# A change to a kernel

A Trainium2 kernel in Tile for eight cores. Each change is traced through the code before it is run; then its result is given, and at the end why.

## The inputs

From the reference program:

~~~python
D_MODEL = 1024
BATCH = 1
SEQ = 1024
DEPTH = 2
N_META = 16
EPS = 1e-6
SSD_D_INNER = 2 * D_MODEL
SSD_HEAD_DIM = 64
SSD_HEADS = SSD_D_INNER // SSD_HEAD_DIM
SSD_GROUPS = 8
SSD_HPG = SSD_HEADS // SSD_GROUPS
SSD_STATE = 128
SSD_CONV = 4
SSD_CHUNK = 128
SSD_CONV_DIM = SSD_D_INNER + 2 * SSD_GROUPS * SSD_STATE
SSD_IN_DIM = SSD_D_INNER + SSD_CONV_DIM + SSD_HEADS
MLA_HEADS = 16
MLA_NOPE = 64
MLA_ROPE = 32
MLA_V = 64
MLA_QK = MLA_NOPE + MLA_ROPE
MLA_Q_RANK = 384
MLA_KV_RANK = 256
MLA_IN_DIM = MLA_Q_RANK + MLA_KV_RANK + MLA_ROPE
ROPE_THETA = 10000.0
ATTN_BLOCK = 128
D_FF = 4 * D_MODEL
N_SSD_LAYERS = (DEPTH + 1) // 2
N_MLA_LAYERS = DEPTH // 2
kernel_name = "hybrid_ssd_mla_meta_trunk"
_drawn_inputs = setup_float32
def setup_float32(seed: int = 0) -> dict:
    key = jax.random.key(0)
    ks = jax.random.split(key, 24)
    f32 = jnp.float32
    def nrm(k, shape, fan_in):
        return jax.random.normal(k, shape, f32) * (fan_in ** -0.5)
    def gain(k, shape):
        return 1.0 + 0.02 * jax.random.normal(k, shape, f32)
    ns, nm = N_SSD_LAYERS, N_MLA_LAYERS
    dt0 = jnp.exp(jax.random.uniform(ks[7], (ns, SSD_HEADS), f32, np.log(1e-3), np.log(1e-1)))
    return {
        "x": jax.random.normal(ks[0], (BATCH, SEQ, D_MODEL), f32),
        "meta_tokens": jax.random.normal(ks[1], (N_META, D_MODEL), f32),
        "ln_mix": gain(ks[2], (DEPTH, D_MODEL)),
        "ln_mlp": gain(ks[3], (DEPTH, D_MODEL)),
        "ssd_w_in": nrm(ks[4], (ns, D_MODEL, SSD_IN_DIM), D_MODEL),
        "ssd_conv_w": nrm(ks[5], (ns, SSD_CONV, SSD_CONV_DIM), SSD_CONV),
        "ssd_conv_b": 0.02 * jax.random.normal(ks[6], (ns, SSD_CONV_DIM), f32),
        "ssd_dt_bias": dt0 + jnp.log(-jnp.expm1(-dt0)),
        "ssd_a_log": jnp.log(jax.random.uniform(ks[8], (ns, SSD_HEADS), f32, 1.0, 16.0)),
        "ssd_d": 1.0 + 0.1 * jax.random.normal(ks[9], (ns, SSD_HEADS), f32),
        "ssd_norm": gain(ks[10], (ns, SSD_D_INNER)),
        "ssd_w_out": nrm(ks[11], (ns, SSD_D_INNER, D_MODEL), SSD_D_INNER),
        "mla_w_in": nrm(ks[12], (nm, D_MODEL, MLA_IN_DIM), D_MODEL),
        "mla_q_a_norm": gain(ks[13], (nm, MLA_Q_RANK)),
        "mla_w_q_b": nrm(ks[14], (nm, MLA_Q_RANK, MLA_HEADS * MLA_QK), MLA_Q_RANK),
        "mla_kv_a_norm": gain(ks[15], (nm, MLA_KV_RANK)),
        "mla_w_kv_b": nrm(ks[16], (nm, MLA_KV_RANK, MLA_HEADS * (MLA_NOPE + MLA_V)), MLA_KV_RANK),
        "mla_q_norm": gain(ks[17], (nm, MLA_QK)),
        "mla_k_norm": gain(ks[18], (nm, MLA_QK)),
        "mla_w_out": nrm(ks[19], (nm, MLA_HEADS * MLA_V, D_MODEL), MLA_HEADS * MLA_V),
        "mlp_w_up": nrm(ks[20], (DEPTH, D_MODEL, D_FF), D_MODEL),
        "mlp_w_down": nrm(ks[21], (DEPTH, D_FF, D_MODEL), D_FF),
    }
def setup_float32(seed=0):
    import zlib
    import numpy as np
    out = dict(_drawn_inputs(seed))
    spreads = {}
    factors = {'ln_mlp': 2.932,
     'ssd_norm': 3.664,
     'mla_q_a_norm': 8.0,
     'mla_kv_a_norm': 8.0,
     'mla_q_norm': 8.0,
     'mla_k_norm': 8.0}
    for name, (base, spread) in spreads.items():
        noise = np.random.default_rng([zlib.crc32(name.encode()), seed]).standard_normal(out[name].shape)
        drawn = base * np.exp(spread * noise) if base else spread * noise
        out[name] = __import__('jax').numpy.asarray(drawn.astype(out[name].dtype))
    for name, factor in factors.items():
        out[name] = (out[name] * factor).astype(out[name].dtype)
    return out
def setup_inputs():
    return {k: jnp.asarray(v).astype(jnp.bfloat16) for k, v in setup_float32(0).items()}
~~~

## The kernel

This version passes the check below. Parts that the changes do not touch are left out, as marked.

~~~python
import numpy as np
import ml_dtypes
from concourse import mybir, bass
AF = mybir.ActivationFunctionType
OP = mybir.AluOpType
AX = mybir.AxisListType
BF = mybir.dt.bfloat16
F32 = mybir.dt.float32
FH = mybir.dt.float16
SCL = 2.0 ** -6
# ... lines 11 to 19 stand in the diff
def _consts():
    i = np.arange(128)
    ident = np.eye(128)
    U = (i[:, None] <= i[None, :]) * 1.0
    SL = (i[:, None] > i[None, :]) * 1.0
    ones = np.ones((128, 128))
    mT = np.where(i[:, None] > i[None, :], NEG, 0.0)
    mN = mT.T.copy()
    blk = np.kron(np.eye(2), np.ones((64, 64)))
# ... lines 29 to 37 left out
    pack = np.concatenate([ident, U, SL, ones, mT, mN, blk, sel, ss], axis=1)
# ... lines 39 to 43 left out
    tq = np.concatenate([c32, c32, s32, s32], 0)[:, 16:]
# ... lines 45 to 53 left out
    return (pack.astype(ml_dtypes.bfloat16), ident.astype(np.float32),
            np.ascontiguousarray(tq).astype(np.float16), tk.astype(np.float32), hsel.astype(np.float16))
def kernel(tc, ins, outs):
    nc = tc.nc
    pe, dve, act, pool_e, sp = nc.tensor, nc.vector, nc.scalar, nc.gpsimd, nc.sync
    def dbg(name, ap):
        if DBG is None:
            return
        d = nc.dram_tensor("dbg_" + name, list(ap.shape), ap.dtype, kind="Internal")
        nc.sync.dma_start(out=d[tuple(slice(None) for _ in ap.shape)], in_=ap)
        DBG.append("dbg_" + name)
    pid_s = sp.partition_id()
    cpack, cident, ctq, ctk, chsel = _consts()
    d_pack = nc.inline_tensor(cpack, name="cpack")
# ... lines 68 to 72 left out
    PIECES = [(0, 272, [0, 1, 2]), (272, 256, [3, 4]), (528, 256, [5, 6]), (784, 256, [7, 8])]
    from contextlib import ExitStack
    es = ExitStack()
    with es:
        per = es.enter_context(tc.sbuf_pool(name="per", bufs=1))
        wp = es.enter_context(tc.sbuf_pool(name="wp", bufs=NW))
        ps = es.enter_context(tc.psum_pool(name="ps", bufs=8))
        def bank(dt=F32):
            if dt == F32:
                return ps.tile([128, 512], F32, name="bk", tag="bk")
            return ps.tile([128, 1024], dt, name="bkb", tag="bk")
        pack = per.tile([128, 9, 128], BF, name="pack")
        identf = per.tile([128, 128], F32, name="identf")
        identh = per.tile([128, 128], FH, name="identh")
        eps2 = per.tile([128, 1], F32, name="eps2")
        epsc = per.tile([128, 1], F32, name="epsc")
# ... lines 89 to 95 stand in the diff
        wkv = per.tile([128, 2, 256], BF, name="wkv")
        wqn = per.tile([128, 3, 128], BF, name="wqn")
        wkn = per.tile([128, 2, 128], BF, name="wkn")
        tkl = per.tile([64, 130], F32, name="tkl")
        tq = per.tile([128, 1024], FH, name="tq")
        gaA = per.tile([128, 8, 2, 66], FH, name="gaA")
        gaB = per.tile([128, 8, 2, 64], FH, name="gaB")
        ident, U, SL, ones, mT, mN, blk, sel, ssm = [pack[:, i, :] for i in range(9)]
# ... lines 104 to 107 left out
        wo0, wo1 = ins["ssd_w_out"][0], ins["mla_w_out"][0]
# ... lines 109 to 111 left out
        for l in range(2):
# ... lines 113 to 115 left out
            for m in range(8):
                wl.append(rows(ins["mlp_w_up"][l], 0, 512 * m))
            for half in range(2):
                for kk in range(4):
                    wl.append(rows(ins["mlp_w_down"][l], 8 * kk, 512 * half))
        wt = []
        extra = []
        wpx = es.enter_context(tc.sbuf_pool(name="wpx", bufs=NX, side="right"))
# ... lines 124 to 126 left out
        cap = [20]
        gate_on = []
        def pred(j):
            if j in EXTRA:
                mine, n = [i for i in range(j) if i in EXTRA], NX
            else:
                mine, n = [i for i in range(j) if i not in EXTRA], NW
            return mine[-n] if len(mine) >= n else -1
        def prefetch(now):
            while len(wt) < min(cap[0], len(wl)):
                j = len(wt)
                if pred(j) >= now or (j in EXTRA and not extra):
                    return
                if j in EXTRA:
# ... lines 141 to 143 left out
                d = sp.dma_start(out=t[:, :, :], in_=wl[j])
                for g in gate_on:
                    tc.add_manual_dep(d.ins, g.ins.name, mybir.DependencyInfo(mybir.DependencyClass.Sync, mybir.DependencyReason.DATA), reason="exchange first")
                if j >= 20:
                    tc.add_manual_dep(d.ins, wd[j - 2].ins.name, mybir.DependencyInfo(mybir.DependencyClass.Sync, mybir.DependencyReason.DATA), reason="short queue")
                wd.append(d)
                wt.append(t)
        def gated(g, upto, now):
            gate_on.append(g)
            cap[0] = upto
            prefetch(now)
            gate_on.clear()
# ... lines 156 to 163 left out
        with s1:
            sb = s1.enter_context(tc.sbuf_pool(name="ssd", bufs=1))
            sx = ExitStack()
            win = wide(BF)[:, 0:4096].rearrange("p (k f) -> p k f", k=8)
            hA, hB = [wide(FH)[:, 0:4096].rearrange("p (s a n) -> p s a n", s=8, a=8) for u in range(2)]
            wide4 = wide(BF)
            winz = wide4[:, 0:2048].rearrange("p (k f) -> p k f", k=8)
            dg = wide4[:, 2048:4096].rearrange("p (i f) -> p i f", i=16)
            raw = wide(FH)[:, 0:4172].rearrange("p (m t) -> p m t", m=4)
            extra.append(True)
            hS = sb.tile([128, 8, 146], FH, name="hS")
            hsel = sb.tile([64, 4], FH, name="hsel")
            hp = sx.enter_context(tc.sbuf_pool(name="hp", bufs=1))
            wdt = hp.tile([128, 8, 32], BF, name="wdt")
            w3 = ins["ssd_w_in"][0].rearrange("(k p) f -> p k f", p=128)
            xo = [hp.tile([66 - 2 * u, 1024], BF, name=f"xo{u}") for u in range(2)]
            La = sb.tile([128, 8, 512], FH, name="La")
            L0 = sb.tile([16, 4, 16], FH, name="L0")
            Ea = sb.tile([128, 8, 512], FH, name="Ea")
            act.preload_act_table_set("natural_log_exp_and_others")
            prA = sb.tile([16, 128], BF, name="prA")
            par3 = sb.tile([128, 12], BF, name="par3")
            act.dma_start(out=pack[:, 0, :], in_=d_pack[:, 0:128])
            act.dma_start(out=prA[:], in_=ins["ln_mix"].rearrange("l (k p) -> (l k) p", p=128))
            sp.dma_start(out=xo[0][0:64, :], in_=ins["x"][0, bass.ds(pid_s * 64, 64), :])
# ... lines 189 to 201 stand in the diff
            dve.memset(epsc[:], EPS)
            dve.memset(eps2[:], EPS * SCL * SCL)
            dve.memset(raw[:, :, 0:3], 0.0)
            ld = sp.dma_start
            cb, cw = ins["ssd_conv_b"][0], ins["ssd_conv_w"][0]
            for m, off in enumerate([pid_s * 256, pid_s * 256 + 128, pid_s * 128 + 2048, pid_s * 128 + 3072]):
                ld(out=prB[6 + 4 * m:10 + 4 * m, :], in_=cw[:, bass.ds(off, 128)])
            ld(out=prB[0:2, :], in_=ins["ssd_norm"][0, bass.ds(pid_s * 256, 256)].rearrange("(k p) -> k p", p=128))
            ld(out=prB[2:4, :], in_=cb[bass.ds(pid_s * 256, 256)].rearrange("(k p) -> k p", p=128))
            ld(out=prB[4:5, :], in_=cb[bass.ds(pid_s * 128 + 2048, 128)].rearrange("(k p) -> k p", p=128))
            ld(out=prB[5:6, :], in_=cb[bass.ds(pid_s * 128 + 3072, 128)].rearrange("(k p) -> k p", p=128))
            dve.tensor_copy(out=identh[:], in_=ident)
            ta = bank(BF)
            pe.transpose(ta[:, 0:16], prA[:], ident[0:16, 0:16])
            dve.tensor_copy(out=parf[:, 0:16], in_=ta[:, 0:16])
            dtx = sb.tile([128, 36], F32, name="dtx")
            dve.memset(dtx[:], -100.0)
            aneg = sb.tile([128, 4], F32, name="aneg")
# ... lines 220 to 223 left out
            gn = parf[:, 0:8].unsqueeze(2)
            bd = bank()
            for u in range(2):
                n = 66 - 2 * u
                x = xo[u]
                junk = hp.tile([66, 1024], BF, name="junk", tag="junk", bufs=2)
                act.activation(out=junk[:n, 0:512], in_=x[:, 0:512], func=AF.Square, accum_out=ss[:n, 2 * u:2 * u + 1])
                dve.scalar_tensor_tensor(out=junk[:n, 512:1024], in0=x[:, 512:1024], scalar=1.0, in1=x[:, 512:1024], op0=OP.mult, op1=OP.mult,
                                         accum_out=ss[:n, 2 * u + 1:2 * u + 2])
                r = hp.tile([66, 1], F32, name=f"r{u}")
                dve.tensor_tensor(out=r[:n], in0=ss[:n, 2 * u:2 * u + 1], in1=ss[:n, 2 * u + 1:2 * u + 2], op=OP.add)
                act.activation(out=r[:n], in_=r[:n], func=AF.Ln, scale=1.0 / 1024, bias=epsc[:n])
                act.activation(out=r[:n], in_=r[:n], func=AF.Exp, scale=-0.5)
                x2 = hp.tile([66, 1024], FH, name="x2", tag="x2", bufs=2)
                dve.tensor_scalar(out=x2[:n], in0=x[:], scalar1=r[:n], scalar2=None, op0=OP.mult)
# ... lines 239 to 242 left out
                dve.tensor_tensor(out=hg_[u][:], in0=tv[:, :, 0:64], in1=gn.to_broadcast([128, 8, 64]), op=OP.mult)
                if u == 0:
                    hm = hs[:, 0:16].rearrange("p (k n) -> p k n", k=8)
                    dve.tensor_tensor(out=hm, in0=tv[:, :, 64:66], in1=gn.to_broadcast([128, 8, 2]), op=OP.mult)
# ... lines 247 to 271 left out
            pool_e.dma_start(out=prC[19:21, :], in_=ins["mla_kv_a_norm"][0].rearrange("(k p) -> k p", p=128))
            qn, kn_ = ins["mla_q_norm"], ins["mla_k_norm"]
            for r, g, segs in ((21, qn, [(0, 0, 64), (64, 0, 64)]), (22, kn_, [(0, 0, 64), (64, 0, 64)]),
                               (23, qn, [(0, 64, 32), (32, 64, 32), (64, 80, 16), (80, 64, 16), (96, 80, 16), (112, 64, 16)]),
                               (24, kn_, [(0, 64, 32), (32, 80, 16), (48, 64, 16)])):
                for d0, s0, n in segs:
                    pool_e.dma_start(out=prC[r:r + 1, d0:d0 + n], in_=g[0:1, s0:s0 + n])
            sx.close()
            rc_ = s1.enter_context(tc.sbuf_pool(name="rec", bufs=1))
            wk = s1.enter_context(tc.sbuf_pool(name="wk", bufs=4))
            dtm = sb.tile([64, 8, 2], FH, name="dtm")
            dta = sb.tile([128, 36], F32, name="dta")
            dtT = sb.tile([128, 36], F32, name="dtT")
            adt = sb.tile([128, 36], FH, name="adt")
            lnd = sb.tile([128, 36], F32, name="lnd")
            nb = sb.tile([128, 36], F32, name="nb")
            ex = sb.tile([128, 2, 36], F32, name="ex")
            dtd = sb.tile([128, 36], F32, name="dtd")
            act.activation(out=aneg[:], in_=par3[:, 4:8], func=AF.Exp)
            def dtpath():
                dtb = bank()
                bb = par3[:, 0:4]
# ... lines 294 to 302 left out
                dve.tensor_tensor(out=dtx[0:16, 0:4], in0=dtb[0:16, 0:4], in1=bb[0:16, :], op=OP.add)
                dve.tensor_tensor(out=v3(dtx, 1), in0=v3(dtb, 1), in1=bb.unsqueeze(1).to_broadcast([128, 8, 4]), op=OP.add)
                act.activation(out=dta[:], in_=dtx[:], func=AF.Abs)
                act.activation(out=dta[:], in_=dta[:], func=AF.Exp, scale=-1.0)
                act.activation(out=dta[:], in_=dta[:], func=AF.Ln, bias=1.0)
                dve.scalar_tensor_tensor(out=dtT[:], in0=dtx[:], scalar=0.0, in1=dta[:], op0=OP.max, op1=OP.add)
                dve.scalar_tensor_tensor(out=v3(adt, 0), in0=v3(dtT, 0), scalar=-1.0, in1=aneg[:].unsqueeze(1).to_broadcast([128, 9, 4]), op0=OP.mult, op1=OP.mult)
                dve.tensor_scalar(out=lnd[:], in0=dtT[:], scalar1=1e-37, scalar2=None, op0=OP.max)
                act.activation(out=lnd[:], in_=lnd[:], func=AF.Ln)
            def cums():
                ab = bank()
                av = ab[:, 0:108].rearrange("p (a c) -> p a c", a=3)
                for i, mat in enumerate((U, SL, ones)):
                    pe.matmul(av[:, i, :], lhsT=mat, rhs=adt[:], start=True, stop=True)
# ... lines 317 to 334 stand in the diff
            def after(a, b):
                tc.add_manual_dep(a.ins, b.ins.name, mybir.DependencyInfo(mybir.DependencyClass.NoSync, mybir.DependencyReason.DATA), reason="tables")
            def own(u, p, k):
                s0 = 4 * (p % 2)
                return (hA, hB)[u][:, s0:s0 + 4, k, :]
            def inproj(p, m):
                b = bank()
                bv = b[:, 0:256].rearrange("p (s n) -> p s n", s=4)
                for k in range(8):
                    mm = pe.matmul(bv, lhsT=win[:, k, 128 * m:128 * m + 128], rhs=own(p // 2, p, k), start=(k == 0), stop=(k == 7))
                if p == 0 and m == 2:
                    gate_on.append(mm)
                t0 = 19 + 256 * p
                dve.tensor_copy(out=raw[:, m, t0:t0 + 256], in_=b[:, 0:256])
            def inproj_meta():
                b = bank()
                for m in range(4):
                    bv = b[:, 16 * m:16 * m + 16].rearrange("p (s n) -> p s n", s=8)
                    for k in range(8):
                        pe.matmul(bv, lhsT=win[:, k, 128 * m:128 * m + 128], rhs=hS[:, :, 2 * k:2 * k + 2], start=(k == 0), stop=(k == 7), skip_group_check=True)
                dve.tensor_copy(out=raw[:, :, 3:19], in_=b[:, 0:64].rearrange("p (m t) -> p m t", m=4))
            def conv(p, m):
                t0, N, _ = PIECES[p]
                b2 = bank()
                for q in range(4):
                    pe.matmul(b2[:, :N], lhsT=dg[:, 4 * m + q, :], rhs=raw[:, m, t0 + q:t0 + q + N], start=(q == 0), stop=(q == 3))
                a = act.activation(out=xbc[:, m, t0:t0 + N], in_=b2[:, :N], func=AF.Silu, bias=parf[:, 39 + m:40 + m])
                after(a, state["exp"])
                state["silu"] = a
            def gate(p, h):
                t0, N, _ = PIECES[p]
# ... lines 366 to 371 left out
                bv = b[:, N - 256:N].rearrange("p (s n) -> p s n", s=4)
                for k in range(8):
                    pe.matmul(bv, lhsT=winz[:, k, 128 * h:128 * h + 128], rhs=own(u, p, k), start=(k == 0), stop=(k == 7), skip_group_check=True)
                a = act.activation(out=sz[:, h, t0:t0 + N], in_=b[:, :N], func=AF.Silu)
                after(a, state["exp"])
                state["silu"] = a
            def lv(c):
                return L0[:] if c == 0 else La[:, c - 1, :].rearrange("p (j l) -> p j l", j=4)
            def decay(c):
# ... lines 381 to 386 left out
                if c > 0:
                    act.activation(out=Ea[:, c - 1, :], in_=A[:], func=AF.Exp)
                pe.matmul(Av[:L, :, :L], lhsT=ident[:L, :L], rhs=mT[:L, :L].unsqueeze(1).to_broadcast([L, 4, L]),
                          start=False, stop=True, skip_group_check=True)
                Lv = lv(c)
                for j in range(4):
                    state["exp"] = act.activation(out=Lv[:L, j, :L], in_=Av[:L, j, :L], func=AF.Exp, bias=nb[:L, 4 * c + j:4 * c + j + 1])
            def late_loads():
                def hold(d):
                    tc.add_manual_dep(d.ins, gate_on[0].ins.name, mybir.DependencyInfo(mybir.DependencyClass.Sync, mybir.DependencyReason.DATA), reason="exchange first")
# ... lines 397 to 403 stand in the diff
                hold(sp.dma_start(out=tq[:], in_=d_tq[:, :]))
                hold(sp.dma_start(out=identf[:], in_=d_ident[:, :]))
# ... lines 406 to 416 stand in the diff
                if i == 5:
                    cums()
                if i >= 6 and i - 6 < 9:
# ... lines 420 to 437 stand in the diff
            def front(c):
                t0, L = CH[c]
                tp = bank(FH)
                for m in range(3):
                    pe.transpose(tp[:L, 128 * m:128 * m + 128], xbc[:, m, t0:t0 + L], identh[:])
                cbS = bank()
                pe.matmul(cbS[:L, 0:L], lhsT=xbc[:, 2, t0:t0 + L], rhs=xbc[:, 3, t0:t0 + L], start=True, stop=True)
                CEv = None
                if c > 0:
                    CEv = Ea[:, c - 1, :].rearrange("p (j l) -> p j l", j=4)
                    pool_e.tensor_tensor(out=CEv, in0=xbc[:, 3, t0:t0 + L].unsqueeze(1).to_broadcast([128, 4, L]),
                                         in1=CEv, op=OP.mult)
                xB = wk.tile([128, 384], FH, name="xB", tag="xB")
                act.activation(out=xB[:L], in_=tp[:L, 0:384], func=AF.Copy)
                xde = wk.tile([128, 256], FH, name="xde", tag="xde")
                if c < 8:
                    (dve if c % 2 else pool_e).tensor_tensor(out=xde[:L].rearrange("p (j f) -> p j f", j=4), in0=xB[:L, 0:256].rearrange("p (j f) -> p j f", j=4),
                                         in1=dtd[:L, 4 * c:4 * c + 4].unsqueeze(2).to_broadcast([L, 4, 64]), op=OP.mult)
                M = wk.tile([128, 512], FH, name="M", tag="M")
                Mv = M[:].rearrange("p (j l) -> p j l", j=4)
                dve.tensor_tensor(out=Mv[:L, :, :L], in0=cbS[:L, 0:L].unsqueeze(1).to_broadcast([L, 4, L]),
                                  in1=lv(c)[:L, :, :L], op=OP.mult)
                fr[c] = (xB, xde, Mv, CEv)
            def update(c):
                t0, L = CH[c]
                xB, xde, Mv, CEv = fr[c]
                S = bank()
                pe.matmul(S[:, 0:256], lhsT=xB[:L, 256:384], rhs=xde[:L], start=True, stop=True)
                stb = wk.tile([128, 256], FH, name="stb", tag="stb")
                if c == 0:
                    dve.tensor_copy(out=stb[:], in_=S[:, 0:256])
                else:
                    dve.tensor_tensor(out=stb[:], in0=S[:, 0:256], in1=stt["t"][:], op=OP.add)
                if c < 7:
                    t = wk.tile([128, 256], F32, name="std", tag="std")
                    pool_e.tensor_tensor(out=t[:].rearrange("p (j f) -> p j f", j=4), in0=stb[:].rearrange("p (j f) -> p j f", j=4),
                                         in1=ex[:, 1, 4 * c + 4:4 * c + 8].unsqueeze(2).to_broadcast([128, 4, 64]), op=OP.mult)
                    stt["t"] = t
                stt[c] = stb
            def out_y(c):
# ... lines 478 to 481 left out
                for h in range(2):
                    pe.matmul(yv[:, h, :], lhsT=dD[:, h, :], rhs=xbc[:, h, t0:t0 + L], start=(h == 0), stop=False, skip_group_check=True)
                for j in range(4):
                    h, jj = j // 2, j % 2
                    r = slice(64 * jj, 64 * jj + 64)
                    pe.matmul(yv[r, h, :], lhsT=xB[:L, 64 * j:64 * j + 64], rhs=Mv[:L, j, :L], start=False, stop=(c == 0), skip_group_check=True)
                    if c > 0:
                        pe.matmul(yv[r, h, :], lhsT=stt[c - 1][:, 64 * j:64 * j + 64], rhs=CEv[:, j, :], start=False, stop=True, skip_group_check=True)
                dve.tensor_tensor(out=gT[:, :, t0:t0 + L], in0=yv, in1=sz[:, :, t0:t0 + L], op=OP.mult)
                p = 0 if c < 3 else (c - 1) // 2
                if c in (0, 3, 5, 7):
                    sqp_[p] = wk.tile([128, 2, 272], BF, name="sqg", tag="sqg", bufs=2)
                o = t0 - PIECES[p][0]
# ... lines 495 to 509 stand in the diff
                                                 scalar=parf[:, 37 + h:38 + h],
                                                 in1=rg[:, s0 - t0:s0 - t0 + n].rearrange("p (s t) -> p s t", s=ns), op0=OP.mult, op1=OP.mult)
                    if t0 == 0:
                        put(gnA[:, :, h, 0:2], 0, 16, 8)
                        put(gnA[:, 0:4, h, 2:66], 16, 256, 4)
                    elif t0 == 272:
                        put(gnA[:, 4:8, h, 2:66], t0, 256, 4)
                    elif t0 == 528:
                        put(gnB[:, 0:4, h, :], t0, 256, 4)
                    else:
                        put(gnB[:, 4:8, h, :], t0, 256, 4)
# ... lines 521 to 523 left out
                    cc.remote_dma_broadcast_einops(dst[:], src[:], remote_sem=recv, rearrange="R p S h n -> S p R h n")
                    cc.wait_inc(recv, 16, acquire=[dst[:]])
            def late_params():
                tb = bank(BF)
                pe.transpose(tb[:, 0:26][:, 0:25], prC[:], ident[0:25, 0:25])
                dve.tensor_copy(out=parf[:, 16:37], in_=tb[:, 0:21])
# ... lines 530 to 537 stand in the diff
            front(0)
# ... lines 539 to 572 stand in the diff
            b = bank()
            for k in range(8):
                pe.matmul(b[:, :N], lhsT=ones, rhs=sqt[:, k, n0:n0 + N], start=(k == 0), stop=(k == 7))
            lg = mw.tile([128, 130], F32, name="lg", tag="lg")
            act.activation(out=lg[:, :N], in_=b[:, :N], func=AF.Ln, scale=SCL * SCL / 1024, bias=eps2[:])
            return lg
        hg = mp.tile([128, 8, 130], FH, name="hg", tag="hg", bufs=2)
        sqt = mp.tile([128, 8, 130], BF, name="sqt", tag="sqt", bufs=2)
        ws = take(4)
        bks = [bank() for _ in range(3)]
        for ga_, n0, nn in ((gaA, 0, 66), (gaB, 66, 64)):
            for m in range(8):
                o = (m % 3) * 130 + n0
                for k in range(16):
# ... lines 587 to 593 stand in the diff
            dve.tensor_tensor(out=hres[:, m, :], in0=b, in1=hres[:, m, :], op=OP.add)
            act.activation(out=hg[:, m, :], in_=hres[:, m, :], func=AF.Copy, scale=gsc[:, 16 + m:17 + m])
            act.activation(out=sqt[:, m, :], in_=hres[:, m, :], func=AF.Square)
        dbg("h1", hres[:])
        lg = log_ms(sqt, 0, 130)
        r2 = mp.tile([128, 130], F32, name="r2")
        act.activation(out=r2[:], in_=lg[:], func=AF.Exp, scale=-1.0)
        aT = mp.tile([128, 32, 130], FH, name="aT", tag="aT")
        for m in range(32):
# ... lines 603 to 609 left out
            if m - m0 == 2 or m == 31:
# ... lines 611 to 614 left out
                dve.tensor_tensor(out=aT[:, m0:m0 + n, :], in0=rv_, in1=rv_, op=OP.mult)
        hg1 = mp.tile([128, 8, 130], FH, name="hg1", tag="hg", bufs=2)
        sq1 = mp.tile([128, 8, 130], BF, name="sq1", tag="sqt", bufs=2)
        HALF = ((0, 66), (66, 64))
        cap[0] = 22
        ws = take(8)
        def down0(u):
            n0, nn = HALF[u]
            for m in range(8):
# ... lines 624 to 628 left out
                c = slice(n0, n0 + nn)
                dve.tensor_tensor(out=t[:, :nn], in0=b[:, :nn], in1=r2[:, c], op=OP.mult)
                dve.tensor_tensor(out=hres[:, m, c], in0=t[:, :nn], in1=hres[:, m, c], op=OP.add)
                act.activation(out=hg1[:, m, c], in_=hres[:, m, c], func=AF.Copy, scale=gsc[:, 8 + m:9 + m])
                act.activation(out=sq1[:, m, c], in_=hres[:, m, c], func=AF.Square)
        s2 = ExitStack()
# ... lines 635 to 641 stand in the diff
            vA = at.tile([128, 9, 128], FH, name="vA")
            pool_e.memset(vA[:, 8, :], 0.0)
            latl = [at.tile([128, 6, HALF[u][1]], FH, name=f"latl{u}") for u in range(2)]
            latg = [at.tile([128, 8, 6, HALF[u][1]], FH, name=f"latg{u}") for u in range(2)]
            for u in range(2):
                pool_e.memset(latl[u][:, 2, :], 0.0)
            def latents(u):
                n0, N = HALF[u]
                c = slice(n0, n0 + N)
                lgh = log_ms(sq1, n0, N)
                e1 = aw.tile([128, 66], F32, name="e1", tag="e1")
                act.activation(out=e1[:, :N], in_=lgh[:, :N], func=AF.Exp)
                dve.tensor_scalar(out=e1[:, :N], in0=e1[:, :N], scalar1=EPS, scalar2=None, op0=OP.mult)
                r1h = aw.tile([64, 66], F32, name="r1h", tag="r1h")
                act.activation(out=r1h[:, :N], in_=lgh[0:64, :N], func=AF.Exp, scale=-0.5)
                b = bank()
                us = []
                for i, m in enumerate((5, 3, 4, 0, 1, 2)):
                    v = b[:, i * N:(i + 1) * N]
                    for k in range(8):
                        lw = wmla[:, k, 128 * m:128 * m + 128] if m < 5 else wpe[:, k, :]
# ... lines 663 to 665 left out
                kt = aw.tile([64, 66], F32, name="kt", tag="kt")
                dve.tensor_tensor(out=kt[:, :N], in0=us[0][0:64], in1=tkl[:, c], op=OP.mult)
                dve.tensor_tensor(out=L[32:64, 2, :], in0=us[0][0:32], in1=r1h[0:32, :N], op=OP.mult)
                kr = aw.tile([32, 66], F32, name="kr", tag="kr")
                dve.tensor_tensor(out=kr[:, :N], in0=kt[0:32, :N], in1=kt[32:64, :N], op=OP.add)
                dve.tensor_tensor(out=L[0:32, 2, :], in0=kr[:, :N], in1=r1h[0:32, :N], op=OP.mult)
                dve.tensor_copy(out=L[64:96, 2, :], in_=L[0:32, 2, :])
                sql = aw.tile([128, 5, 66], BF, name="sql", tag="sql")
                act.activation(out=sql[:, 0:2, :N], in_=b[:, N:3 * N].rearrange("p (a n) -> p a n", a=2), func=AF.Square)
                act.activation(out=sql[:, 2:5, :N], in_=b[:, 3 * N:6 * N].rearrange("p (a n) -> p a n", a=3), func=AF.Square)
                bs = bank()
                vs = aw.tile([128, 2, 66], F32, name="vs", tag="vs")
                for j, (i0, n, d) in enumerate(((0, 2, 256), (2, 3, 384))):
                    for i in range(n):
                        pe.matmul(bs[:, j * N:(j + 1) * N], lhsT=ones, rhs=sql[:, i0 + i, :N], start=(i == 0), stop=(i == n - 1))
                    dve.scalar_tensor_tensor(out=vs[:, j, :N], in0=bs[:, j * N:(j + 1) * N], scalar=1.0 / d, in1=e1[:, :N], op0=OP.mult, op1=OP.add)
                act.activation(out=vs[:, :, :N], in_=vs[:, :, :N], func=AF.Ln)
                act.activation(out=vs[:, :, :N], in_=vs[:, :, :N], func=AF.Exp, scale=-0.5)
                for j, slots in enumerate((((0, 1, 35), (1, 2, 36)), ((3, 3, 32), (4, 4, 33), (5, 5, 34)))):
                    for sl, i, g in slots:
                        dve.scalar_tensor_tensor(out=L[:, sl, :], in0=us[i], scalar=parf[:, g:g + 1], in1=vs[:, j, :N], op0=OP.mult, op1=OP.mult)
# ... lines 687 to 708 left out
            def do_k(piece):
                t0, N = ((0, 272), (272, 256), (528, 512))[piece]
# ... lines 711 to 731 left out
            def do_v(half):
                bv = bank()
                for i in range(4):
                    for j in range(2):
                        for k in range(2):
                            pe.matmul(bv[64 * j:64 * j + 64, i * 128:(i + 1) * 128], lhsT=latg[half][:, 2 * i + j, k, 2 - 2 * half:66 - 2 * half],
                                      rhs=wkvv[:, k, :, 64:128], start=(k == 0), stop=(k == 1), skip_group_check=True)
                act.activation(out=vA[:, 4 * half:4 * half + 4, :], in_=bv[:].rearrange("p (a f) -> p a f", a=4), func=AF.Copy)
            def do_vm():
# ... lines 741 to 743 left out
                for k in range(2):
                    pe.matmul(bv[0:16, 0:128], lhsT=latm[:, k, :], rhs=wkvv[:, k, :, 64:128], start=(k == 0), stop=(k == 1))
                act.activation(out=vA[0:16, 8, :], in_=bv[0:16, 0:128], func=AF.Copy)
            def do_q(Q):
                T = slice(Q * 512, Q * 512 + 512)
                bn, bp = bank(), bank()
                for (b, lw) in ((bp, wqpe), (bn, wqn)):
# ... lines 751 to 753 left out
                tt = aw.tile([128, 512], FH, name="tt", tag="tt")
                dve.tensor_tensor(out=tt[:], in0=bp[:], in1=tq[:, T], op=OP.mult)
                sqp = aw.tile([128, 512], BF, name="sqp", tag="sqe")
                act.activation(out=sqp[0:64, :], in_=bp[0:64, :], func=AF.Square)
                sqn = aw.tile([128, 512], BF, name="sqn", tag="sqk")
                act.activation(out=sqn[:], in_=bn[:], func=AF.Square)
                dve.tensor_scalar(out=qH[0][0:64, T], in0=bn[0:64, :], scalar1=gqs[0:64], scalar2=None, op0=OP.mult)
                act.activation(out=qH[1][0:64, T], in_=bn[64:128, :], func=AF.Copy, scale=gqs[64:128])
# ... lines 762 to 764 left out
                act.activation(out=qH[1][64:96, T], in_=br[64:96, :], func=AF.Copy)
                b = bank()
                for d in range(4):
                    c = slice(128 * d, 128 * d + 128)
                    pe.matmul(b[:, 2 * d:2 * d + 2], lhsT=sqn[:, c], rhs=blk[:, 0:128:64], start=True, stop=False)
                    pe.matmul(b[:, 2 * d:2 * d + 2], lhsT=sqp[0:64, c], rhs=sel[0:64, 0:128:64], start=False, stop=True)
                r = rq[:, 4 * Q:4 * Q + 4, :].rearrange("p a b -> p (a b)")
                act.activation(out=r, in_=b[:, 0:8], func=AF.Ln, scale=1.0 / 96, bias=epsc[:])
                act.activation(out=r, in_=r, func=AF.Exp, scale=-0.5)
                dve.tensor_scalar(out=r, in0=r, scalar1=float(16 * 96 ** -0.5), scalar2=None, op0=OP.mult)
                return qmm
# ... lines 776 to 785 stand in the diff
                pieces = [(p0, min(512, nk - p0)) for p0 in range(0, nk, 512)]
                npc = len(pieces)
                mp_ = aw.tile([128, 4], F32, name="mp_", tag="mp_", bufs=6)
                sm = aw.tile([128, 4], F32, name="sm", tag="sm", bufs=6)
                bs = []
                for pi, (p0, n) in enumerate(pieces):
# ... lines 792 to 795 left out
                    if has:
                        pe.matmul(b[:, d0 - p0:d1 - p0], lhsT=ident, rhs=mN[:, d0 - dp:d1 - dp], start=True, stop=False, skip_group_check=True)
# ... lines 798 to 807 left out
                dve.tensor_tensor(out=nm, in0=nm, in1=rqc, op=OP.mult)
                for pi, (p0, n) in enumerate(pieces):
                    act.activation(out=P[:, p0:p0 + n], in_=bs[pi][:, :n], func=AF.Exp, bias=nm, scale=rqc, accum_out=sm[:, pi:pi + 1])
                un[(i, h)] = [P, sm, npc]
            def ptrans(i, h):
                P, sm, npc = un[(i, h)]
                PT = aw.tile([128, 9, 128], FH, name="PT", tag="PT")
                nb = i + 2
                for b0 in range(0, nb, 8):
                    n = min(8, nb - b0)
                    t = bank(FH)
                    for j in range(n):
                        x = b0 + j
                        c0 = (128 if i == 0 else 256) if x == i + 1 else (128 * x if x < 2 else 16 + 128 * x)
                        pe.transpose(t[:, j * 128:(j + 1) * 128], P[:, c0:c0 + 128], identh[:])
# ... lines 823 to 825 left out
                    else:
                        act.activation(out=PT[:, b0:b0 + n, :], in_=tv, func=AF.Copy)
                un[(i, h)].append(PT)
            def pv(i, h):
                P, sm, npc, PT = un[(i, h)]
                if h == 0:
                    un[i] = (bank(), aw.tile([128, 2, 64], FH, name="on", tag="on"))
# ... lines 833 to 959 left out
~~~

## The check

Each version is built for the chip and then run in the instruction-level simulator with its race detector on. The run must end, and the outputs must be finite and agree with the reference within bounds. A version can fail by a data race, a semaphore race, a deadlock, NaN or inf, wrong values, a read of memory that it has not written, or a refusal by the build. The simulator fills memory that was never written with NaN and refuses most reads of bytes that still belong to an earlier tile. Tile gives a tile its slot at its first write; tiles of one tag take their slots in the order in which the code first writes them, while other ready work may be reordered; a deadlock over slots is found when the kernel is built. The race detector takes semaphore waits and drains, with what follows from them, as order. Queue order serves between TensorE's matmuls and transposes, except in the row-tile case below; on another engine it does not order a compute instruction's write after an earlier compute instruction's read, whatever the distance. It also counts as data races, when nothing orders them, two engines on one PSUM bank and 32-partition quadrant, reads included; two matmuls from different row tiles of one tiling mode into one bank and quadrant; and two Pool instructions in which different Q7 cores both read or both write the same 16 partitions, the cores being counted from each operand's start partition. A wait on an engine's compute instruction covers its earlier compute instructions. Most reads of SBUF or PSUM bytes last written under another tensor's name are refused, padding included.

## Change 1, to the kernel above

~~~diff
--- before.py
+++ after.py
@@ -11,9 +11,9 @@
 G = [list(range(8))]
 EPS = 1e-6
 NEG = -1e30
-NW = 7
+NW = 8
 NX = 5
-EXTRA = {7, 8, 9, 10, 11, 19, 20, 21, 22, 23, 31, 32, 33, 34, 35}
+EXTRA = {8, 9, 10, 11, 12, 21, 22, 23, 24, 25, 34, 35, 36, 37, 38}
 DBG = None
 def input_shard_spec():
     return {}
@@ -89,7 +89,7 @@
         gsc = per.tile([128, 32], F32, name="gsc")
         parf = per.tile([128, 76], F32, name="parf")
         hres = per.tile([128, 8, 130], F32, name="hres")
-        wmla = per.tile([128, 8, 672], BF, name="wmla")
+        wmla = per.tile([128, 5376], BF, name="wmla", tag="wm")[:, :].rearrange("p (k f) -> p k f", k=8)
         wpe = per.tile([128, 8, 64], BF, name="wpe")
         wq = per.tile([128, 3, 192], BF, name="wq")
         wqpe = per.tile([128, 3, 128], BF, name="wqpe")
@@ -189,13 +189,13 @@
             sp.dma_start(out=xo[0][64:66, :], in_=ins["meta_tokens"][bass.ds(pid_s * 2, 2), :])
             sp.dma_start(out=xo[1][:], in_=ins["x"][0, bass.ds(pid_s * 64 + 512, 64), :])
             act.dma_start(out=wdt[:], in_=w3[:, :, 6144:6176], allow_slow_non_contiguous=True)
+            sp.dma_start(out=win[:, :, 256:384], in_=w3[:, :, bass.ds(pid_s * 128 + 4096, 128)])
+            sp.dma_start(out=win[:, :, 384:512], in_=w3[:, :, bass.ds(pid_s * 128 + 5120, 128)])
+            sp.dma_start(out=win[:, :, 0:256], in_=w3[:, :, bass.ds(pid_s * 256 + 2048, 256)])
+            sp.dma_start(out=pack[:, 1:9, :], in_=d_pack[:, 128:1152].rearrange("p (a b) -> p a b", a=8))
             sp.dma_start(out=hsel[:], in_=d_hsel[bass.ds(pid_s, 1), :, :].rearrange("a p f -> (a p) f"), allow_slow_non_contiguous=True)
             for i, nm in enumerate(("ssd_dt_bias", "ssd_a_log", "ssd_d")):
                 sp.dma_start(out=par3[:, 4 * i:4 * i + 4], in_=ins[nm][0:1, bass.ds(pid_s * 4, 4)].to_broadcast([128, 4]), allow_slow_non_contiguous=True)
-            sp.dma_start(out=win[:, :, 256:384], in_=w3[:, :, bass.ds(pid_s * 128 + 4096, 128)])
-            sp.dma_start(out=pack[:, 1:9, :], in_=d_pack[:, 128:1152].rearrange("p (a b) -> p a b", a=8))
-            sp.dma_start(out=win[:, :, 384:512], in_=w3[:, :, bass.ds(pid_s * 128 + 5120, 128)])
-            sp.dma_start(out=win[:, :, 0:256], in_=w3[:, :, bass.ds(pid_s * 256 + 2048, 256)])
             prB = sb.tile([22, 128], BF, name="prB")
             prC = sb.tile([25, 128], BF, name="prC")
             dve.memset(prC[:], 0.0)
@@ -317,18 +317,6 @@
                 dve.scalar_tensor_tensor(out=nb[:], in0=av[:, 0, :], scalar=-1.0, in1=lnd[:], op0=OP.mult, op1=OP.add)
                 act.activation(out=ex[:], in_=av[:, 1:3, :], func=AF.Exp)
                 dve.tensor_tensor(out=dtd[:], in0=dtT[:], in1=ex[:, 0, :], op=OP.mult)
-            tb = bank(BF)
-            pe.transpose(tb[:, 0:22], prB[:], ident[0:22, 0:22])
-            dve.tensor_copy(out=parf[:, 37:59], in_=tb[:, 0:22])
-            pool_e.tensor_copy(out=parf[:, 72:76], in_=par3[:, 8:12])
-            for i in [8 + j for j in range(8)] + list(range(8)):
-                pool_e.tensor_scalar(out=dg[:, i, :], in0=ident, scalar1=parf[:, 43 + i:44 + i], scalar2=1.0, op0=OP.mult, op1=OP.mult)
-            dD = sb.tile([128, 2, 128], BF, name="dD")
-            for h in range(2):
-                for jj in range(2):
-                    r = slice(64 * jj, 64 * jj + 64)
-                    pool_e.tensor_scalar(out=dD[r, h, :], in0=ident[r, :], scalar1=parf[r, 72 + 2 * h + jj:73 + 2 * h + jj], scalar2=1.0,
-                                         op0=OP.mult, op1=OP.mult)
             xbc = rc_.tile([128, 4, 1040], FH, name="xbc")
             sz = rc_.tile([128, 2, 1040], FH, name="sz")
             state = {"silu": None, "exp": None}
@@ -397,7 +385,7 @@
                 hold(sp.dma_start(out=winz[:, :, :], in_=w3[:, :, bass.ds(pid_s * 256, 256)]))
                 hold(sp.dma_start(out=wq[:], in_=ins["mla_w_q_b"][0].rearrange("(k p) f -> p k f", p=128)[:, :, bass.ds(pid_s * 192, 192)]))
                 hold(sp.dma_start(out=wkv[:], in_=ins["mla_w_kv_b"][0].rearrange("(k p) f -> p k f", p=128)[:, :, bass.ds(pid_s * 256, 256)]))
-                hold(sp.dma_start(out=wmla[:], in_=ins["mla_w_in"][0].rearrange("(k p) f -> p k f", p=128)))
+                hold(sp.dma_start(out=wmla, in_=ins["mla_w_in"][0].rearrange("(k p) f -> p k f", p=128)))
                 cap[0] = 2
                 prefetch(0)
                 hold(sp.dma_start(out=tkl[:], in_=d_tk[bass.ds(pid_s, 1), :, :].rearrange("a p f -> (a p) f")))
@@ -406,11 +394,26 @@
                 cap[0] = NW
                 prefetch(0)
                 gate_on.clear()
+            dD = sb.tile([128, 2, 128], BF, name="dD")
+            def diagonals():
+                tb = bank(BF)
+                pe.transpose(tb[:, 0:22], prB[:], ident[0:22, 0:22])
+                dve.tensor_copy(out=parf[:, 37:59], in_=tb[:, 0:22])
+                pool_e.tensor_copy(out=parf[:, 72:76], in_=par3[:, 8:12])
+                for i in [8 + j for j in range(8)] + list(range(8)):
+                    pool_e.tensor_scalar(out=dg[:, i, :], in0=ident, scalar1=parf[:, 43 + i:44 + i], scalar2=1.0, op0=OP.mult, op1=OP.mult)
+                for h in range(2):
+                    for jj in range(2):
+                        r = slice(64 * jj, 64 * jj + 64)
+                        pool_e.tensor_scalar(out=dD[r, h, :], in0=ident[r, :], scalar1=parf[r, 72 + 2 * h + jj:73 + 2 * h + jj], scalar2=1.0,
+                                             op0=OP.mult, op1=OP.mult)
             jobs = [(p, m) for p in range(4) for m in (2, 3, 0, 1)]
             for i in range(16):
                 inproj(*jobs[i])
                 if i == 0:
                     late_loads()
+                if i == 1:
+                    diagonals()
                 if i == 4:
                     inproj_meta()
                     dtpath()
@@ -420,18 +423,6 @@
                     decay(i - 6)
             cap[0] = NW + 1
             prefetch(0)
-            wqv = wq[:].rearrange("p k (h f) -> p k h f", h=2)
-            wkvv = wkv[:].rearrange("p k (h f) -> p k h f", h=2)
-            for k in range(2):
-                pool_e.tensor_copy(out=wkn[:, k, :].rearrange("p (h f) -> p h f", h=2), in_=wkvv[:, k, :, 0:64])
-            for k in range(3):
-                pool_e.tensor_copy(out=wqn[:, k, :].rearrange("p (h f) -> p h f", h=2), in_=wqv[:, k, :, 0:64])
-                pool_e.tensor_copy(out=wqpe[:, k, 0:64].rearrange("p (h f) -> p h f", h=2), in_=wqv[:, k, :, 64:96])
-                pool_e.tensor_copy(out=wqpe[:, k, 64:128].rearrange("p (h f) -> p h f", h=2)[:, :, 0:16], in_=wqv[:, k, :, 80:96])
-                pool_e.tensor_copy(out=wqpe[:, k, 64:128].rearrange("p (h f) -> p h f", h=2)[:, :, 16:32], in_=wqv[:, k, :, 64:80])
-            pool_e.tensor_copy(out=wpe[:, :, 0:32], in_=wmla[:, :, 640:672])
-            pool_e.tensor_copy(out=wpe[:, :, 32:48], in_=wmla[:, :, 656:672])
-            pool_e.tensor_copy(out=wpe[:, :, 48:64], in_=wmla[:, :, 640:656])
             gT = rc_.tile([128, 2, 1040], FH, name="gT")
             sqp_ = {}
             fr, stt = {}, {}
@@ -495,15 +486,16 @@
                 act.activation(out=sqp_[p][:, :, o:o + L], in_=gT[:, :, t0:t0 + L], func=AF.Square)
             gnA = rc_.tile([128, 8, 2, 66], FH, name="gnA")
             gnB = rc_.tile([128, 8, 2, 64], FH, name="gnB")
+            o256 = sb.tile([128, 128], BF, name="o256")
+            dve.tensor_scalar(out=o256[:], in0=ones, scalar1=1.0 / 256, scalar2=None, op0=OP.mult)
             def gnorm(p):
                 t0, N, _ = PIECES[p]
                 b = bank()
                 for h in range(2):
-                    pe.matmul(b[:, :N], lhsT=ones, rhs=sqp_[p][:, h, 0:N], start=(h == 0), stop=(h == 1))
+                    pe.matmul(b[:, :N], lhsT=o256[:], rhs=sqp_[p][:, h, 0:N], start=(h == 0), stop=(h == 1))
                 rg = wk.tile([128, 272], F32, name="rg", tag="rg", bufs=2)
-                a = act.activation(out=rg[:, :N], in_=b[:, :N], func=AF.Ln, scale=1.0 / 256, bias=epsc[:])
-                after(a, state["silu"])
-                act.activation(out=rg[:, :N], in_=rg[:, :N], func=AF.Exp, scale=-0.5)
+                act.activation(out=rg[:, :N], in_=b[:, :N], func=AF.Copy)
+                pool_e.tensor_scalar(out=rg[:, :N], in0=rg[:, :N], scalar1=EPS, scalar2=-0.5, op0=OP.add, op1=OP.pow)
                 for h in range(2):
                     def put(dst, s0, n, ns):
                         dve.scalar_tensor_tensor(out=dst, in0=gT[:, h, s0:s0 + n].rearrange("p (s t) -> p s t", s=ns),
@@ -530,8 +522,8 @@
                 dve.tensor_copy(out=parf[:, 59:63], in_=tb[:, 21:25])
                 dve.tensor_scalar(out=gsc[:], in0=parf[:, 0:32], scalar1=SCL, scalar2=None, op0=OP.mult)
             cg = [(conv, 0, m) for m in (2, 3, 0, 1)]
-            fill = [(f, 1, m) for f, p, m in cg] + [(gate, p, h) for p in (1, 2) for h in (0, 1)]
-            fill += [(f, 2, m) for f, p, m in cg] + [(gate, 3, 0), (gate, 3, 1)] + [(f, 3, m) for f, p, m in cg]
+            fill = [(f, 1, m) for f, p, m in cg] + [(f, 2, m) for f, p, m in cg]
+            fill += [(gate, p, h) for p in (1, 2) for h in (0, 1)] + [(f, 3, m) for f, p, m in cg] + [(gate, 3, 0), (gate, 3, 1)]
             for m in (2, 3, 0, 1):
                 conv(0, m)
             gate(0, 0)
@@ -539,34 +531,47 @@
             gate(0, 1)
             front(1)
             front(2)
+            update(0)
             for c in range(9):
-                for i in range([4, 4, 4, 6, 0, 0, 0, 0, 0][c]):
+                for i in range([4, 4, 4, 4, 2, 0, 0, 0, 0][c]):
                     f, p, m = fill.pop(0)
                     f(p, m)
                     if i == 0:
-                        update(c)
-                if c in (1, 2, 3):
-                    cap[0] = (8, 9, 10, 11)[c]
+                        update(c + 1)
+                if 5 <= c < 7:
+                    update(c + 1)
+                if c in (1, 2, 3, 4):
+                    cap[0] = (9, 10, 12, 13)[c - 1]
                     prefetch(0)
-                if 4 <= c < 8:
-                    update(c)
                 if c + 3 < 9:
                     front(c + 3)
-                if c == 8:
+                if c == 6:
                     exch(gaA, gnA)
                 out_y(c)
+                if c == 2:
+                    gnorm(0)
                 if c == 4:
+                    gnorm(1)
                     late_params()
                     pl = act.preload_act_table_set("natural_log_exp_and_others")
                     after(pl, state["silu"])
                     state["silu"] = pl
-                if c == 5:
-                    gnorm(0)
                 if c == 6:
-                    gnorm(1)
-            gnorm(2)
+                    gnorm(2)
             gnorm(3)
             exch(gaB, gnB)
+            wqv = wq[:].rearrange("p k (h f) -> p k h f", h=2)
+            wkvv = wkv[:].rearrange("p k (h f) -> p k h f", h=2)
+            for k in range(2):
+                pool_e.tensor_copy(out=wkn[:, k, :].rearrange("p (h f) -> p h f", h=2), in_=wkvv[:, k, :, 0:64])
+            for k in range(3):
+                pool_e.tensor_copy(out=wqn[:, k, :].rearrange("p (h f) -> p h f", h=2), in_=wqv[:, k, :, 0:64])
+                pool_e.tensor_copy(out=wqpe[:, k, 0:64].rearrange("p (h f) -> p h f", h=2), in_=wqv[:, k, :, 64:96])
+                pool_e.tensor_copy(out=wqpe[:, k, 64:128].rearrange("p (h f) -> p h f", h=2)[:, :, 0:16], in_=wqv[:, k, :, 80:96])
+                pool_e.tensor_copy(out=wqpe[:, k, 64:128].rearrange("p (h f) -> p h f", h=2)[:, :, 16:32], in_=wqv[:, k, :, 64:80])
+            pool_e.tensor_copy(out=wpe[:, :, 0:32], in_=wmla[:, :, 640:672])
+            pool_e.tensor_copy(out=wpe[:, :, 32:48], in_=wmla[:, :, 656:672])
+            pool_e.tensor_copy(out=wpe[:, :, 48:64], in_=wmla[:, :, 640:656])
         mp = es.enter_context(tc.sbuf_pool(name="mp", bufs=1))
         mw = es.enter_context(tc.sbuf_pool(name="mw", bufs=3))
         def log_ms(sqt, n0, N):
@@ -587,7 +592,7 @@
                     mm = pe.matmul(bks[m // 3][:, o:o + nn], lhsT=ws[2 * (m // 4) + k // 8][:, k % 8, (m % 4) * 128:(m % 4) * 128 + 128],
                                    rhs=ga_[:, k // 2, k % 2, :], start=(k == 0), stop=(k == 15), skip_group_check=True)
                     if n0 == 66 and m == 0 and k == 0:
-                        gated(mm, 12, 0)
+                        mmB = mm
         cap[0] = 20
         for m in range(8):
             b = bks[m // 3][:, (m % 3) * 130:(m % 3) * 130 + 130]
@@ -635,7 +640,8 @@
         with s2:
             at = s2.enter_context(tc.sbuf_pool(name="at", bufs=1))
             aw = s2.enter_context(tc.sbuf_pool(name="aw", bufs=2))
-            pool_e.tensor_scalar(out=tq[:], in0=tq[:], scalar1=parf[:, 61:62], scalar2=1.0 / 16, op0=OP.mult, op1=OP.mult)
+            tqs = pool_e.tensor_scalar(out=tq[:], in0=tq[:], scalar1=parf[:, 61:62], scalar2=1.0 / 16, op0=OP.mult, op1=OP.mult)
+            tc.add_manual_dep(tqs.ins, mmB.ins.name, mybir.DependencyInfo(mybir.DependencyClass.Sync, mybir.DependencyReason.DATA), reason="later")
             dve.tensor_scalar(out=tkl[:], in0=tkl[:], scalar1=parf[0:64, 62:63], scalar2=None, op0=OP.mult)
             gqs = at.tile([128, 1], F32, name="gqs")
             dve.tensor_scalar(out=gqs[:], in0=parf[:, 59:60], scalar1=1.0 / 16, scalar2=None, op0=OP.mult)
@@ -776,10 +782,12 @@
             oT = [at.tile([128, 8, 64], FH, name=f"oT{i}") for i in range(2)]
             oa = [mp.tile([128, 8, 64], FH, name=f"oa{i}") for i in range(2)]
             un = {}
+            pbig = per.tile([128, 5376], FH, name="pbig", tag="wm")
+            Ps = [pbig[:, 1152 * i:1152 * i + 1152] for i in range(4)]
             def scores(i, h):
                 nk = 16 + 128 * (i + 1)
                 qs = slice(i * 128, i * 128 + 128)
-                P = aw.tile([128, 1152], FH, name="P", tag="P", bufs=4)
+                P = Ps[(2 * i + h) % 4]
                 if i < 2:
                     pool_e.memset(P[:, nk:nk + 112], 0.0)
                 dp = (0, 128)[i] if i < 2 else nk - 128
~~~

### Trace

1. Hunks in order.
- NW 7→8, EXTRA re-spaced: tags of `wp` and `wpx`.
- `wmla` becomes a flat tile under tag "wm", viewed as (8, 672).
- The `win` and `pack` loads move ahead of the `hsel` and `par3` loads on SP.
- The `prB` transpose and the `dg`, `dD` builders leave the prologue and become `diagonals()`, called at i == 1 of the `inproj` loop.
- The `wkn/wqn/wqpe/wpe` copies move after `exch(gaB, gnB)`.
- `gnorm` uses a new `o256`, an ACT Copy, and a Pool add/pow.
- The order of `fill`, `update`, `gnorm`, `exch` and the prefetch caps changes.
- `gated(mm, 12, 0)` becomes `mmB = mm`, used as a dependency of `tqs`.
- `P` becomes a slice of `pbig`, tag "wm".

2. Does EXTRA fit eight plus five slots? The period is 13: wp takes 0-7, 13-20, 26-33; wpx takes 8-12, 21-25, 34-38. From the printed takes and the printed `wl` loop, layer 0 uses 4+8+8 tiles (0-19), and the loop adds the same 16 MLP tiles for layer 1. `pred(13)`: mine = 0..7, so 0. `pred(20)` = 7, `pred(21)` = 8, `pred(33)` = 20, `pred(34)` = 21. In each of these cases `pred` names the tile of the same tag eight (`wp`) or five (`wpx`) places back. Before `take(8)`, cap 22 admits j = 20 and 21, whose predecessors 7 and 8 are already consumed up-tiles. An index in EXTRA beyond the list is inert through `min(cap[0], len(wl))`. `take` itself and the later caps are left out.

3. Can the extra slots be had without a cycle? The five `wide` tiles (win, hA, hB, wide4, raw) fill `wpx`. After the `inproj` loop, cap 9 gives j = 8, which gets the slot of `win`, last read by `inproj`. At c = 1 cap is 9 and nothing happens. At c = 2 cap 10 gives j = 9: gates of p = 1 have run, so hA (u = 0) is finished. At c = 3 cap 12 gives j = 10 and 11: conv(3) is finished, so `raw` is free; j = 11 waits for `gate(3, ...)`, which is coded at c = 4. Does gate(3) depend on that DMA? It reads `winz`, hB and PSUM, all loaded earlier, so it goes ahead while SP waits. At c = 4 cap 13 gives j = 12 after both gates. `wide4` and hB are then free. The slot chain has an exit at every trip.

4. Loads. `win` is first written before the memset of `raw`. `late_loads` writes `winz` at i == 0, `diagonals` writes `dg` at i == 1, disjoint columns 0:2048 and 2048:4096 of `wide4`. `conv` is the first reader of `dg` and of `parf[:, 39 + m]`; it comes after the loop. `dtpath` (i == 4) reads `par3` directly in the printed lines. `dD` is first read in `out_y`. So every moved write precedes its reader. The Pool builders split at partition 64: `dD` slices start at 0 and 64, and both use cores 0-3 on different partitions with different outputs; this order within the block is untouched. The next Pool work is `xde` of `front(0)`, starting at partition 0, then full-width work writing other tiles. No common written bytes appear.

5. The fill schedule. Counts 4+4+4+4+2 = 18; the list holds conv1 4, conv2 4, gates 4, conv3 4, gates 2 = 18. `front(3)` at c = 0 needs xbc from 272: conv1 done in c = 0. `front(5)` at c = 2 needs conv2, done at c = 1. `front(7)` at c = 4 needs conv3, done at c = 3. `out_y(3)` needs sz of piece 1, gated at c = 2; `out_y(5)` likewise; `out_y(7)` needs gate 3, done at c = 4. All values exist.

6. Updates. `update(0)` stands before the loop; c = 0..4 run update 1..5 at i == 0; c = 5, 6 run 6 and 7. Each `fr[c+1]` exists: fronts 0-2 first, then c+3. Could "stb" with four slots stall? Before `out_y(c)` the live ones are c-1, c, c+1: three. `xB` and `M`: `front(c+3)` comes before `out_y(c)`, so c..c+3 are live, exactly four. `xde` is released by the earlier update. No slot deadlock.

7. `gnorm`. Piece 0 is squares of chunks 0-2, and gnorm(0) follows out_y(2); gnorm(1) follows out_y(4); gnorm(2) follows out_y(6); gnorm(3) the loop. "sqg" holds two. `exch(gaA, gnA)` at c == 6 comes after gnorm 0 and 1, which fill both parts of `gnA` (0:2 and 2:66 for s 0-3 and 4-7). `gnB` is filled by 2 and 3 before `exch(gaB...)`. The scalar `parf[:, 37 + h]` was written by `diagonals`, not by `late_params`, so gnorm(0) may precede the latter.

8. Is the new arithmetic equal? 1/256 is exact in bf16, so PSUM holds the mean; ACT copies it to SBUF `rg`; Pool computes (mean + 1e-6)^-0.5. The old form was exp(-0.5 ln(mean + eps)). Pool touches only SBUF, which the Trainium skill requires on its PSUM page; the operands are fp32 with immediates. Whether Pool carries `pow` the Trainium skill does not say; this stays a residual risk, not a finding. The input is positive, so no NaN. `o256` is written in full by DVE before its first matmul. The dropped `after(a, state["silu"])` ordered an Ln that no longer exists; ACT Copy needs no table switch, since the skill's ScalarE page puts copy in every set.

9. The moved weight copies. `wkn`, `wqn`, `wqpe`, `wpe` are read first in `latents` and `do_q`, `do_k`, coded after. The `wpe` copies read `wmla`, still the live tile of "wm". The sources of the moved copies were loaded in `late_loads`.

10. `pbig` in the slot of `wmla`: both are 5376 two-byte elements, one slot. `pbig` gets it at its first write, the Pool memset in the first `scores`, which must wait for the last `wmla` reader in `latents`. The calls of `latents` and `scores` are left out; a `latents` call coded after a `scores` call could be a cycle, if its reads of `wmla` had to wait for work behind that `scores` call. The printed lines show nothing of the kind.

11. `Ps`: 4 × 1152 = 4608 ≤ 5376. For i = 0, nk = 144, memset 144:256, and `ptrans` reads 0:128 and 128:256. For i = 1, nk = 272, memset 272:384, reads to 384. For i = 7, nk = 1040; x = 7 reads 912:1040 and x = 8 reads 256:384, all written. Could a slice be overwritten before it is read? (2i + h) % 4 repeats every two values of i; for calls in rising (i, h) it matches the old four-buffer rotation. The driving order is left out. Overlaps inside `pbig` are ordinary tracked hazards, and all bytes read carry the name `pbig`.

12. `tqs` waits on `mmB`, which is the matmul at n0 == 66, m == 0, k == 0, assigned once and coded earlier; the argument order matches `d.ins, g.ins.name`. `mmB` needs gaB, whose exchange is earlier too. No cycle.

13. Space: phase one grows by 8192 B for wp and 256 B for `o256`; the attention phase gains 8192 and loses 4 × 2304 = 9216 B. The total cannot be formed from the printed lines.

14. Weighing: no fault is established. The riskiest new access is `pbig` over `wmla`, ordered by the shared tag "wm", with `pool_e.memset(P[:, nk:nk + 112], 0.0)` as first write. Left over are `pow` on Pool, space, and the hidden call order. The forecast is a pass.

Verdict before the run: it passes the check (chance of passing: 76 in 100).

### Result

The version was refused by the build.

~~~text
AssertionError: tensor_scalar on nc.gpsimd: op0=add and op1=pow must each be one of bypass, add, subtract, mult, max, min, is_equal, is_gt, is_ge, is_le, is_lt, the Pool engine's TENSOR_SCALAR op set (neuron-cc: NCC_IXCG966 "Instruction engine check failed (Pool)"; a bit-vector op pair is a Vector-engine-only form there, NCC_IBIR766). not_equal and the bit-vector ops run on nc.vector.tensor_scalar; divide, pow, mod and abs_max on neither engine's tensor_scalar
~~~

## Trying a fix

The message refuses `tensor_scalar` on `nc.gpsimd` with `op0=add` and `op1=pow`. Change 1 put that pair into `gnorm`; it is the only printed `OP.pow`. Of the pair, `add` is in the Pool set and `pow` is not. The message also bars `pow` from Vector's `tensor_scalar`, so another engine does not cure it. A repair must supply (mean + EPS)^-0.5 otherwise. ScalarE's `Ln`, then `Exp` with scale -0.5, gives it: `o256` already holds 1/256, so `Ln` takes the PSUM mean with bias `epsc` and no scale. The change had dropped this pair and called `gnorm(0)` at c == 2 and `gnorm(1)` at c == 4 before `pl`, where `Silu` work is current. Placing both calls directly after `pl` keeps `Ln` behind the last `Silu` and still ahead of `exch(gaA, gnA)` at c == 6.

~~~diff
--- before.py
+++ after.py
@@ -495,6 +495,7 @@
                     pe.matmul(b[:, :N], lhsT=o256[:], rhs=sqp_[p][:, h, 0:N], start=(h == 0), stop=(h == 1))
                 rg = wk.tile([128, 272], F32, name="rg", tag="rg", bufs=2)
-                act.activation(out=rg[:, :N], in_=b[:, :N], func=AF.Copy)
-                pool_e.tensor_scalar(out=rg[:, :N], in0=rg[:, :N], scalar1=EPS, scalar2=-0.5, op0=OP.add, op1=OP.pow)
+                a = act.activation(out=rg[:, :N], in_=b[:, :N], func=AF.Ln, bias=epsc[:])
+                after(a, state["silu"])
+                act.activation(out=rg[:, :N], in_=rg[:, :N], func=AF.Exp, scale=-0.5)
                 for h in range(2):
                     def put(dst, s0, n, ns):
@@ -549,12 +550,11 @@
                     exch(gaA, gnA)
                 out_y(c)
-                if c == 2:
-                    gnorm(0)
                 if c == 4:
-                    gnorm(1)
                     late_params()
                     pl = act.preload_act_table_set("natural_log_exp_and_others")
                     after(pl, state["silu"])
                     state["silu"] = pl
+                    gnorm(0)
+                    gnorm(1)
                 if c == 6:
                     gnorm(2)
~~~

No `OP.pow` remains, and `Ln` with `Exp` is the form that the passing kernel used. "sqg" has two slots: pieces 0 and 1 fill them, and both `gnorm` calls precede the first write of piece 2 at c == 5, so no cycle forms. `gnA` is complete before c == 6. The patch adds no tile. The refusal came early, so the total space, the "wm" reuse and Pool core overlaps around `diagonals()` are still untested; a pass is likelier than not. Chance of passing: 66 in 100.

The patched version passed the check.

The pass confirms that the refusal is cured: `Ln` and `Exp` replace the barred pair, and `o256` with the early `exch(gaA, gnA)` stays. It gives up the root on Pool and `gnorm(0)` at `c == 2`. Moving the two calls was not tested apart from the replacement, so its need is unproven. The patched version was not run on a chip. No other printed place needs this mend.

## Why change 1 failed

The deciding rule is the build's own: both ops of a Pool `tensor_scalar` must be in that engine's op set, however sound the formula is on paper. Before the change these lines were safe because ScalarE took the inverse root as `AF.Ln` followed by `AF.Exp`, and the Pool `tensor_scalar` calls printed there used `OP.mult` alone.

On a chip. The build refuses this version, so no program exists and nothing reaches a chip.

The trace in hindsight. Step 8 went wrong. It reached the exact instruction, checked memory, dtype and the sign of the input, then set the question of `pow` on Pool aside: "this stays a residual risk, not a finding". The printed code offered a warning. `OP.pow` stands nowhere else in it, its other printed inverse roots are Ln followed by Exp, and its other printed Pool `tensor_scalar` calls use only `OP.mult` pairs. That pattern does not prove the rule, but a refusal by the build counts as a failure, so the doubt deserved more weight than the chance of 76 gave it.

Step 4 names the cores of the `dD` builders but settles the Pool work after them by common written bytes, while the check goes by groups of 16 partitions and counts reads as well. Its outcome stands, since the patched version keeps that order and passed.

Step 13 could form no space total. The patched version keeps every tile of the change and passed, so the space sufficed.

To carry over. When a change puts a new ALU op on `tensor_scalar`, check each of `op0` and `op1` against that engine's op set. The message says `pow` is on neither the Pool nor the Vector engine's `tensor_scalar`.
